# A change to a kernel

A Trainium2 kernel in raw Bass. Each change is traced through the code before it is run; then its result is given, and at the end why.

## The inputs

From the reference program:

~~~python
D_MODEL = 1024
BATCH = 1
SEQ = 256
DEPTH = 2
DEC_BATCH = 1
DEC_SEQ = 512
PAST_LEN = 128
N_MEM = 256
HY_WIDTH = 512
HY_CONV = 3
HY_EMB = 33
HY_BANDS = (HY_EMB - 1) // 2
HY_ORDER = 64
HY_DECAY_TARGET = 1e-2
HY_FAST_PCT = 0.3
HY_SLOW_PCT = 1.5
SSM_WIDTH = 512
SSM_HEAD_DIM = 64
SSM_HEADS = SSM_WIDTH // SSM_HEAD_DIM
SSM_GROUPS = 2
SSM_STATE = 128
SSM_CONV = 5
SSM_CHUNK = 128
BC_WIDTH = SSM_GROUPS * SSM_STATE
XBC_WIDTH = SSM_WIDTH + 2 * BC_WIDTH
MIX_WIDTH = HY_WIDTH + SSM_WIDTH
IN_WIDTH = 3 * HY_WIDTH + SSM_WIDTH + XBC_WIDTH + 2 * SSM_HEADS
XA_HEADS = 4
XA_HEAD_DIM = D_MODEL // XA_HEADS
D_FF = 4 * D_MODEL
EPS = 1e-5
kernel_name = "hyena_ssd_parallel_encoder"
f32 = jnp.float32
~~~

The reference program's inputs, by name, type and shape:

~~~text
x_prompt: float32 [1, 256, 1024]
x_sample: float32 [1, 512, 1024]
mem_prompt: float32 [1, 256, 1024]
mem_sample: float32 [1, 256, 1024]
norm_mix: float32 [2, 1024]
w_in: float32 [2, 1024, 3088]
hy_conv_w: float32 [2, 3, 1536]
hy_conv_b: float32 [2, 1536]
hy_fw1: float32 [2, 33, 64]
hy_fb1: float32 [2, 64]
hy_fw2: float32 [2, 64, 64]
hy_fb2: float32 [2, 64]
hy_fw3: float32 [2, 64, 1024]
hy_fb3: float32 [2, 1024]
hy_sin_freq: float32 [2, 64]
hy_bias: float32 [2, 512]
hy_norm: float32 [2, 512]
ssm_conv_w: float32 [2, 5, 1024]
ssm_conv_b: float32 [2, 1024]
ssm_dt_bias: float32 [2, 2, 8]
ssm_A_log: float32 [2, 2, 8]
ssm_D: float32 [2, 8]
ssm_norm: float32 [2, 512]
w_out: float32 [2, 1024, 1024]
norm_xattn: float32 [2, 1024]
norm_mem: float32 [2, 1024]
w_q: float32 [2, 1024, 1024]
w_kv: float32 [2, 1024, 2048]
w_o: float32 [2, 1024, 1024]
norm_mlp: float32 [2, 1024]
w_up: float32 [2, 1024, 4096]
w_down: float32 [2, 4096, 1024]
norm_final: float32 [1024]
~~~

## The kernel

This version passes the check below. Parts that the changes do not touch are left out, as marked.

~~~python
from contextlib import ExitStack
import numpy as np
import concourse.bass as bass
from concourse import mybir
F32 = mybir.dt.float32
F32R = mybir.dt.float32r
ALU = mybir.AluOpType
ACT = mybir.ActivationFunctionType
AX = mybir.AxisListType
P = 128
DEPTH = 2
D = 1024
KT = D // P
LP, LS = 256, 512
T = LP + LS
TT = T // P
NMEM = 256
M2 = 2 * NMEM
HY = 512
# ... lines 20 to 24 left out
QUARTERS = 4
# ... lines 26 to 28 left out
SEGS = ((0, LP), (LP, T))
C_IN, C_GATE, C_OUT, C_V0, C_K, C_V1, C_Q, C_O, C_MLP = 0, 20, 24, 32, 36, 44, 48, 56, 64
CH = C_MLP + 16 * QUARTERS
AHEAD = 2
T_IN, T_OUT, T_K, T_Q, T_O, T_MLP = 0, 20, 28, 36, 44, 52
TILES = T_MLP + 64
N_FEAT, N_WIN, N_FWD, N_INV = 0, 1, 4, 10
# ... lines 36 to 64 left out
    def link(self, ins):
        ins.then_inc(self.sem, 1)
        self.n += 1
        self.eng.wait_ge(self.sem, self.base + self.n)
def build_trunk(nc, xT, memT, wstream, dft, fw3, params, consts, yT):
    ctx = ExitStack()
    with ctx:
        def sem(name):
            return ctx.enter_context(nc.semaphore(name))
        BASE = 16512
        TB = 4 * KT * T
        oX, oA, oB = BASE, BASE + TB, BASE + 3 * TB
# ... lines 77 to 80 left out
        def place(name, shape, off, dt=F32):
            return nc.alloc_sbuf_tensor_at(name, shape, dt, offset=off)
# ... lines 83 to 89 left out
        X = place("X", [P, KT, T], oX)
        A_hi, A_lo = place("A_hi", [P, KT, T], oA, F32R), place("A_lo", [P, KT, T], oA + TB, F32R)
        B_hi, B_lo = place("B_hi", [P, KT, T], oB, F32R), place("B_lo", [P, KT, T], oB + TB, F32R)
        raw = place("raw", [P, AHEAD, D], oRAW)
        whi, wlo = place("whi", [P, 2, D], oHI, F32R), place("wlo", [P, 2, D], oLO, F32R)
# ... lines 95 to 97 left out
        rbc = small("rbc", [P, T])
        acc = small("acc", [P, T + 6])
        sq = small("sq", [P, T + 6])
        rmem_bc = small("rmem_bc", [P, M2])
        stat = small("stat", [P, 4, 8])
        rcol, rmem = small("rcol", [P, 8]), small("rmem", [P, 4])
# ... lines 104 to 106 left out
        oE = at[0]
        oRING = oE + 24576 + 4 * 3104
# ... lines 109 to 111 left out
        ysum = place("ysum", [P, TT, SSM], oB + 24576)
        xsf = place("xsf", [P, 4, T], oB + 36864)
        expd = [place(f"expd{i}", [P, 4, P], oB + 36864 + 2048 * i) for i in range(4)]
        wmat = [place(f"wmat{i}", [P, 4, P], oB + 36864 + 8192 + 2048 * i) for i in range(2)]
        gate = place("gate", [P, TT, SSM], oB + 36864)
        bcf = place("bcf", [P, 4, T], oE)
        pad = [place(f"pad{i}", [P, 774], oE + 24576 + 3104 * i) for i in range(2)]
# ... lines 119 to 124 stand in the diff
        ident_r = place("ident_r", [P, P], oRING + 6144, F32R)
# ... lines 126 to 133 stand in the diff
        xtok = place("xtok", [P, TT, SSM], oE + 12288)
        btok = place("btok", [P, TT, GROUPS, P], oRING)
        hst = place("hst", [P, 2, SSM], oE + 24576)
        xw = [place(f"xw{i}", [P, SSM], oE + 24576 + 4096 + 2048 * i) for i in range(2)]
        tmp = place("tmp", [P, SSM], oRING + 6144)
        ysf = place("ysf", [P, 4, T], oE + 12288)
        yh_sq = [sq, place("yh_sq1", [P, T], oA + 7 * 3072), place("yh_sq2", [P, T], oA + 6 * 3072), rbc]
# ... lines 141 to 148 left out
        qfa = place("qfa", [P, 5, T], oA + 32768)
        qfb = place("qfb", [P, 3, T], oE)
        prob = [place(f"prob{i}", [P, TT, NMEM], oE + 9216 + 6144 * i) for i in range(2)]
        probT = [place(f"probT{i}", [P, 2, T], oE + 21504 + 6144 * i) for i in range(2)]
        relu = [place(f"relu{i}", [P, T], oE + 3072 * i) for i in range(2)]
        hidf = [place(f"hidf{i}", [P, T], oE + 6144 + 3072 * i) for i in range(2)]
        outs = place("outs", [P, KT, T], oB)
# ... lines 156 to 170 stand in the diff
            o = CONST[name]
            return cst[:, o + a:o + b]
        def par_(name, i=0, n=1, rows=P):
            o = PAR[name] + i
            return par[0:rows, o:o + n]
# ... lines 176 to 179 left out
        raw_in = [sem(f"raw_in{i}") for i in range(AHEAD)]
# ... lines 181 to 183 left out
        hi_done, neg_done, chunk_used = sem("hi_done"), sem("neg_done"), sem("chunk_used")
        half_used = sem("half_used")
        lo_in = [[sem(f"lo_in{s}_{h}") for h in range(2)] for s in range(2)]
        psum_free = sem("psum_free")
# ... lines 188 to 190 left out
        xg_mix, xg_att, xg_mlp = sem("xg_mix"), sem("xg_att"), sem("xg_mlp")
# ... lines 192 to 200 left out
        fk_mm, fold_h, fold_z = sem("filter_dft"), sem("filters_folded"), sem("z_folded")
        q_cp, itab_in = sem("odd_part_copied"), sem("inverse_tables_in")
        dt_abs, dt_ex = sem("dt_abs"), sem("dt_exp")
        z_t, z_c = sem("z_turned"), sem("z_copied")
        fw_mm, k_cp, nyq, bank_f = sem("forward_dft"), sem("k_copied"), sem("nyquist_copied"), sem("spectrum_done")
        nyq_mm, alt_r = sem("nyquist"), sem("tiles_summed")
        inv_mm, yh_r, yh_s, yh_a = sem("inverse_dft"), sem("hyena_y"), sem("hyena_square"), sem("hyena_acc")
        yh_n, yh_hi, y_rdy = sem("hyena_scaled"), sem("hyena_hi"), sem("mixer_ready")
# ... lines 209 to 215 left out
        yg_r, yg_s, ys_v, ys_q, ys_r, ys_n, ys_t, ys_c, ys_hi = (sem(n) for n in (
# ... lines 217 to 223 left out
        NORMS = 5
# ... lines 225 to 233 left out
        TILE_ORDER = (0, 1, 4, 5, 2, 3)
        Z_TILES = (((3, 5), (2, 4)), ((3, 5), (2, 4)), ((0,), (1,)), ((1,), (0,)), ((2,), (5,)), ((4,), (3,)))
        K_BANKS, S_BANK, O_BANK = ((MB[0], MB[1]), (MB[2], MB[3])), MB[0], MB[1]
# ... lines 237 to 247 left out
        def _(sp):
# ... lines 249 to 254 left out
            sp.dma_start(par[:, :], params[0]).then_inc(s_par, 16)
            def chunks(L, first, number):
                with sp.Fori(0, number // AHEAD) as i:
                    for s in range(AHEAD):
                        c = L * CH + i * AHEAD + (first + s)
                        sp.wait_ge(hi_done, c * 2 + 2)
                        sp.dma_start(raw[:, s, :], wstream[c + AHEAD]).then_inc(raw_in[s], 16)
            with sp.Fori(0, DEPTH) as L:
                sp.dma_start(ring[0:33, 0, 0:T], dft[N_FEAT][0:33, 0:T]).then_inc(ring_in[0], 16)
                chunks(L, 0, C_GATE + 2)
                sp.wait_ge(psum_free, L * TILES + 20 + 2)
                sp.dma_start(fw3_fwd, fw3[L][0:66, 0:HY]).then_inc(fw3_in, 16)
                sp.dma_start(fw3_bwd, fw3[L][0:66, HY:D]).then_inc(fw3_in, 16)
                sp.dma_start(acc[64:66, 0:T], dft[N_FEAT][64:66, 0:T]).then_inc(fw3_in, 16)
                for k in range(2):
                    c = L * CH + C_GATE + 2 + k
                    if k == 1:
                        sp.wait_ge(chunk_used, L * CH + (C_GATE + 2))
                        for n in range(3):
                            sp.dma_start(win[:, n, :], dft[N_WIN + n]).then_inc(win_in, 16)
                    sp.wait_ge(hi_done, c * 2 + 2)
                    sp.dma_start(raw[:, k, :], wstream[c + AHEAD]).then_inc(raw_in[k], 16)
                for n in range(N_FWD, N_INV):
                    u = n - 2
                    if n == N_FWD:
                        sp.wait_ge(off_add, L * 8 + 8)
                    elif u in (N_FWD, N_FWD + 1, N_FWD + 3):
                        sp.wait_ge(fk_mm, L * 12 + (2, 4, None, 8)[u - N_FWD])
                    elif u == N_FWD + 2:
# ... lines 284 to 290 stand in the diff
                    c = L * CH + C_OUT + k
# ... lines 292 to 298 stand in the diff
                chunks(L, C_V0, CH - C_V0)
                sp.wait_ge(xg_mix, L * KT + 2 * KT)
                sp.dma_start(par[:, :], params[L + 1]).then_inc(s_par, 16)
            for k in range(KT):
                sp.wait_ge(out_r, k + 1)
                sp.dma_start(yT[k * P:(k + 1) * P, :], outs[:, k, :]).then_inc(out_done, 16)
            sp.wait_ge(out_done, KT * 16)
        @block.gpsimd
        def _(pool):
            for c in range(DEPTH * CH):
# ... lines 309 to 329 stand in the diff
                act.wait_ge(acc_step, sq_n + 1)
                act.activation(sq[:, 0:T], X[:, m, :], ACT.Square).then_inc(sq_done, 1)
            def std(value, cols=TT, load=False):
                if load:
                    act.preload_act_table(ACT.Sqrt)
                act.wait_ge(st_var, value)
                act.activation(stat[:, 1, 0:cols], stat[:, 0, 0:cols], ACT.Sqrt).then_inc(st_std, 1)
            for m in range(KT):
                if m in (0, 2):
                    act.wait_ge(raw_in[m // 2], 16)
# ... lines 340 to 344 left out
                act.activation(A_hi[:, m, :], X[:, m, :], ACT.Copy, scale=c_("g_first", m, m + 1)).then_inc(g_hi, 1)
            for m in range(KT):
                act.activation(x_sq[:, m, :], X[:, m, :], ACT.Square).then_inc(pre_sq, 1)
            with act.Fori(0, DEPTH) as L:
                act.wait_ge(s_par, L * 16 + 16)
                act.activation(wdt_hi[:, :], par_("wdt", 0, 128), ACT.Copy).then_inc(wdt_h, 1)
                act.activation(negA[:, :], par_("alog", 0, 16), ACT.Exp).then_inc(wdt_h, 1)
                for j in range(20):
                    high_part(L, C_IN + j)
                    if j == 8:
                        act.wait_ge(cum_t, L + 1)
                        act.activation(cumT[:, :, :], MB[2][:, 128:384].rearrange("p (d l) -> p d l", d=2),
                                       ACT.Copy).then_inc(cum_hi, 1)
# ... lines 358 to 381 left out
                    if j >= 8:
# ... lines 383 to 386 left out
                        act.activation(cbs[:, n % 2, :], MB[0][:, 0:P], ACT.Copy).then_inc(cb_c, 1)
                        t, g = n // 2, n % 2
                        for d in range(2):
                            for h in range(4):
                                ins = act.activation(expd[2 * (n % 2) + d][:, h, :], MB[2 + d][:, h * P:(h + 1) * P], ACT.Exp,
                                                     bias=ncum[:, d, t, 4 * g + h:4 * g + h + 1])
                            ins.then_inc(ssd_e, 1)
                def copy_b(i):
                    act.wait_ge(x_t, L * 9 + (7 + i))
                    act.activation(btok[:, 2 * i:2 * i + 2, :, :], B_BANKS[i].rearrange("p (t g n) -> p t g n", t=2, g=2),
                                   ACT.Copy).then_inc(x_c, 1)
                def first_state(s):
                    act.wait_ge(st_mm, L * 8 + (s + 1))
                    act.activation(hst[:, STEPS[s][0], :], S_BANK, ACT.Copy).then_inc(h_up, 1)
                def gates(t):
                    if t < TT - 1:
                        act.wait_ge(gate_mm, L * (TT - 1) + (t + 1))
                    else:
                        act.wait_ge(chunk_used, L * CH + (C_GATE + 4))
                    act.activation(gate[:, t, :], gate_bank(t), ACT.Silu, scale=rcol[:, t:t + 1]).then_inc(gate_ev, 1)
                def copy_z(t):
                    act.wait_ge(z_t, L * TT + t + 1)
# ... lines 409 to 415 stand in the diff
                    act.wait_ge(ys_t, L * TT + t + 1)
# ... lines 417 to 425 stand in the diff
                for i in range(3):
                    copy_b(i)
                first_state(0)
                first_state(1)
                high_part(L, C_GATE + 1)
                high_part(L, C_GATE + 2)
# ... lines 432 to 462 left out
                copy_y(2)
                copy_y(3)
                act.wait_ge(nyq_mm, L + 1)
                act.activation(acc[0:1, 0:HY], GB[2][0:1, :], ACT.Copy).then_inc(nyq, 1)
# ... lines 467 to 478 stand in the diff
                        copy_odd(1, q_sample, INV_SAMPLE)
                    for j in range(4):
                        act.wait_ge(yh_r, L * 8 + (n + j + 1))
                        act.activation(yh_sq[j][:, a:b], yf[:, j, a:b], ACT.Square).then_inc(yh_s, 1)
                std(L * NORMS + 2)
                for j in range(4):
# ... lines 485 to 491 stand in the diff
                    if m >= 2:
                        act.wait_ge(mem_s, L * KT + (m - 1))
                    act.activation(mem_sq[:, m % 2, :], mraw[:, m % 2, :], ACT.Square).then_inc(mem_q, 1)
                for m in range(16):
                    high_part(L, C_V0 + m)
                    if m in (3, 15):
                        h = m // 15
                        if h == 0:
                            std(L * NORMS + 3, 4)
                            act.wait_ge(st_rc, L * NORMS + 3)
                        for t in range(4):
                            act.activation(vt[:, t, h * 512:(h + 1) * 512], MB[t], ACT.Copy,
                                           scale=rmem[:, t:t + 1]).then_inc(v_ev, 1)
                def exps(h):
                    for i in range(3):
# ... lines 507 to 509 left out
                        for t in (2 * i, 2 * i + 1):
                            act.activation(prob[h % 2][:, t, :], sc_bank(t), ACT.Exp, bias=stat[:, 2, t:t + 1],
                                           scale=1.0 / 16.0, accum_out=stat[:, 3, t:t + 1]).then_inc(p_exp, 1)
# ... lines 513 to 599 left out
        def _(pe):
            mm, turn = pe.matmul, pe.transpose
            def three(out, a_hi, a_lo, b_hi, b_lo, start, stop):
                mm(out, a_hi, b_hi, start=start, stop=False)
                mm(out, a_hi, b_lo, start=False, stop=False)
                return mm(out, a_lo, b_hi, start=False, stop=stop)
# ... lines 606 to 612 stand in the diff
                    if k in (0, 4):
                        half_in(c, slot, k // 4)
                    if hook is not None and k in (hook_at or (4,)):
                        hook()
# ... lines 617 to 625 stand in the diff
                    if k == 3:
                        last.then_inc(half_used, 1)
                if ks[1] == KT:
                    last.then_inc(chunk_used, 1)
            def stat_sum(cols=TT, squares=acc, bank=MB[0]):
                for t in range(cols):
                    last = mm(bank[:, t:t + 1], squares[:, t * P:(t + 1) * P], c_("ones", 0, 1), start=True, stop=True)
                last.then_inc(st_sum, 1)
            def stat_bcast(value, r, cols=TT, dst=M[1][:, 256:1024]):
                pe.wait_ge(st_rc, value)
                for t in range(cols):
                    last = mm(dst[:, t * P:(t + 1) * P], r[:, t:t + 1].to_broadcast([P, P]), ident,
                              start=True, stop=True)
                last.then_inc(st_bc, 1)
            pe.wait_ge(s_cst, 16)
            with pe.Fori(0, DEPTH) as L:
# ... lines 642 to 668 left out
                for a, b in SEGS:
                    for k in range(KT):
                        w_hi, w_lo = (w[:, k * 16:(k + 1) * 16] for w in (wdt_hi, wdt_lo))
# ... lines 672 to 768 left out
                def turn_z(t):
# ... lines 770 to 780 left out
                    last.then_inc(z_t, 1)
# ... lines 782 to 793 left out
                def nyquist():
                    pe.wait_ge(alt_r, L * 2 + 2)
                    for b, total in ((2, sq), (3, rbc)):
                        last = mm(GB[b][0:1, :], c_("alt", 0, 1), total[:, 0:HY], start=True, stop=True)
                    last.then_inc(nyq_mm, 1)
                def table(n):
                    pe.wait_ge(ring_in[n % 2], ring_value(L, n))
                    return ring[:, n % 2, :]
                def filter_dft(j, tab, t0, nt, part):
                    if j >= 2:
# ... lines 804 to 810 stand in the diff
                        pe.wait_ge(bank_f, L * 6 + (j - 1))
                    elif j == 1:
                        pe.wait_ge(nyq, L * 2 + 2)
                    for part in range(2):
                        tiles = Z_TILES[j][part]
                        for i, t in enumerate(tiles):
                            o = (part * len(tiles) + i) * P
                            last = mm(Z_BANKS[j % 2][part], tab[:, o:o + P], ztok[:, t, :], start=(i == 0),
                                      stop=(i == len(tiles) - 1))
                    last.then_inc(fw_mm, 1)
                def turn_y(t):
# ... lines 822 to 824 left out
                    if t >= 2:
                        pe.wait_ge(ys_c, L * TT + (t - 1))
                    for j in range(4):
                        last = turn(Y_BANKS[t % 2][:, j * P:(j + 1) * P], ysum[:, t, j * P:(j + 1) * P], ident)
                    last.then_inc(ys_t, 1)
                tab = table(N_FWD)
# ... lines 831 to 834 left out
                tab = table(N_FWD + 1)
# ... lines 836 to 842 left out
                turn_y(4)
                turn_y(5)
                tab = table(N_FWD + 2)
                pe.wait_ge(ys_c, L * TT + TT)
# ... lines 847 to 902 stand in the diff
                        for kk in range(2):
                            half_in(L * CH + c, c % 2, kk)
                            k = 2 * i + kk
                            if h == 0:
# ... lines 907 to 918 left out
                pe.wait_ge(psum_free, L * TILES + T_K + 2)
# ... lines 920 to 925 left out
                for j in range(8):
                    hook = (lambda: stat_bcast(L * NORMS + 4, rcol)) if j == 1 else None
# ... lines 928 to 969 left out
                def up(c, t, first):
                    for m in range(8):
                        hook = (lambda: stat_bcast(L * NORMS + 5, rcol)) if first and m == 1 else None
# ... lines 973 to 988 left out
        def _(dve):
            ch = Chain(dve, v_step)
            link = ch.link
            tt, ts, stt = dve.tensor_tensor, dve.tensor_scalar, dve.scalar_tensor_tensor
            def f(ap):
                return ap.bitcast(F32)
            def variance(value, cols=TT, scale=1.0 / D, bank=MB[0]):
                dve.wait_ge(st_sum, value)
                ts(stat[:, 0, 0:cols], bank[:, 0:cols], scale, EPS, ALU.mult, ALU.add).then_inc(st_var, 1)
            def one_over(value, r, cols=TT):
                dve.wait_ge(st_std, value)
                dve.reciprocal(r[:, 0:cols], stat[:, 1, 0:cols]).then_inc(st_rc, 1)
                dve.wait_ge(st_rc, value)
            def spread(value, dst, src=M[1][:, 256:1024]):
                dve.tensor_copy(dst[:, 0:src.shape[1]], src).then_inc(st_rbc, 1)
# ... lines 1004 to 1009 left out
            def add_square(n, m):
                dve.wait_ge(sq_done, n + 1)
                if m == 0:
                    dve.tensor_copy(acc[:, 0:T], sq[:, 0:T]).then_inc(acc_step, 1)
                else:
                    tt(acc[:, 0:T], acc[:, 0:T], sq[:, 0:T], ALU.add).then_inc(acc_step, 1)
                dve.wait_ge(acc_step, n + 2)
# ... lines 1017 to 1023 stand in the diff
                dve.wait_ge(g_hi, n_hi + 1)
                stt(out=dst[1][:, m, :], in0=X[:, m, :], scalar=gain, in1=f(dst[0][:, m, :]),
                    op0=ALU.mult, op1=ALU.subtract).then_inc(ready, 1)
                add_square(n_sq, m)
            dve.memset(stat[:, 0, :], 0.0).then_inc(psum_free, 1)
            dve.memset(stat[:, 1, :], 0.0).then_inc(psum_free, 1)
            dve.wait_ge(psum_free, 2)
            dve.wait_ge(s_cst, 16)
            for m in range(KT):
                dve.wait_ge(g_hi, m + 1)
                stt(out=A_lo[:, m, :], in0=X[:, m, :], scalar=c_("g_first", m, m + 1), in1=f(A_hi[:, m, :]),
                    op0=ALU.mult, op1=ALU.subtract).then_inc(xg_mix, 1)
            for m in range(1, KT):
                dve.wait_ge(pre_sq, m + 1)
                ins = tt(acc[:, 0:T], x_sq[:, 0, :] if m == 1 else acc[:, 0:T], x_sq[:, m, :], ALU.add)
                if m < KT - 1:
                    link(ins)
                else:
                    ins.then_inc(acc_step, 1)
                    dve.wait_ge(acc_step, 1)
            start = ch.n
            with dve.Fori(0, DEPTH) as L:
                ch.base = L * V_LAYER
                dve.wait_ge(wdt_h, L * 2 + 2)
                tt(wdt_lo[:, :], par_("wdt", 0, 128), f(wdt_hi[:, :]), ALU.subtract).then_inc(wdt_l, 1)
# ... lines 1049 to 1052 left out
                def conv(j, i, taps, w, bias, dst, unpadded=None):
                    dve.wait_ge(chunk_used, L * CH + (j + 1))
# ... lines 1055 to 1058 left out
                    n, first = T + 2, 2 - taps // 2
                    link(ts(dst[:, 0:n], p[:, first:first + n], w(0), bias, ALU.mult, ALU.add))
                    for k in range(1, taps):
# ... lines 1062 to 1066 left out
                        ins = stt(out=dst[:, 0:n], in0=p[:, first + k:first + k + n], scalar=w(k), in1=dst[:, 0:n],
# ... lines 1068 to 1132 left out
                for d in range(2):
                    ins = tt(dA[:, d, :, :], dt_[:, d, :, :],
# ... lines 1135 to 1186 left out
                def pair(a, b):
                    link(tt(a, a, b, ALU.add))
                    return stt(out=b, in0=b, scalar=-2.0, in1=a, op0=ALU.mult, op1=ALU.add)
# ... lines 1190 to 1197 left out
                def update(s):
# ... lines 1199 to 1201 left out
                    if s not in STARTS:
                        link(tt(heads(h), heads(h), over(dec[:, d, t, :], HEADS, 64), ALU.mult))
                        tt(h, h, S_BANK, ALU.add).then_inc(h_up, 1)
                        dve.wait_ge(h_up, L * 8 + (s + 1))
                def take_off(s):
# ... lines 1207 to 1210 left out
                    tt(ysum[:, t, :], ysum[:, t, :], tmp[:, :], ALU.add).then_inc(off_add, 1)
# ... lines 1212 to 1220 left out
                pair(zp[:, :, 0, :], zp[:, :, 1, ::-1]).then_inc(fold_z, 1)
                dve.wait_ge(fw3_in, L * 48 + 48)
                tt(fw3_sum, fw3_fwd, fw3_bwd, ALU.add).then_inc(fw3_r, 1)
                dve.wait_ge(fw3_r, L * 2 + 1)
                tt(fw3_dif, fw3_fwd, fw3_bwd, ALU.subtract).then_inc(fw3_r, 1)
# ... lines 1226 to 1229 left out
                    if s >= 1:
                        take_off(s - 1)
                take_off(NS - 1)
                for i, t in enumerate((2, 3, 4, 5, 0, 1)):
                    dve.wait_ge(f_mm, L * 8 + (3 + i))
# ... lines 1235 to 1260 stand in the diff
                        link(dve.memset(im[0:1, :], 0.0))
                    link(tt(w, bk[0], re, ALU.mult))
                    if tile in (2, 4):
                        r = 32 * (tile // 2 - 1)
                        link(dve.tensor_copy(re[0:1, :], acc[r:r + 1, 0:HY]))
                    link(tt(v, bk[1], re, ALU.mult))
                    link(tt(re, bk[1], im, ALU.mult))
                    link(tt(re, w, re, ALU.subtract))
                    link(tt(im, bk[0], im, ALU.mult))
# ... lines 1270 to 1276 stand in the diff
                def hyena(a, b, banks, odd, n):
                    half = (b - a) // 2
                    for j in range(4):
                        z = yf[:, j, a:b]
                        dve.wait_ge(q_cp, L * 8 + ((j // 2 + 1) * 2 if n == 0 else n + j + 1))
                        link(tt(z[:, 0:half], banks[j][:, 0:half], odd[:, j, :], ALU.add))
                        link(tt(z[:, 2 * half - 1:half - 1:-1], banks[j][:, 0:half], odd[:, j, :], ALU.subtract))
                        tt(z, z, x0f[:, j, a:b], ALU.mult).then_inc(yh_r, 1)
                        if n and j >= 2:
                            hyena_sum(a, b, n, j - 1)
                def hyena_sum(a, b, n, j):
                    dve.wait_ge(yh_s, L * 8 + (n + j + 1))
                    ins = tt(acc[:, a:b], yh_sq[0][:, a:b] if j == 1 else acc[:, a:b], yh_sq[j][:, a:b], ALU.add)
                    if j < 3:
# ... lines 1291 to 1312 stand in the diff
                    stt(out=yf[:, j, :], in0=yf[:, j, :], scalar=par_("hnorm", j), in1=M[1][:, 256:1024],
                        op0=ALU.mult, op1=ALU.mult).then_inc(yh_n, 1)
                scaled(0)
                for j in range(4):
                    if j + 1 < 4:
                        scaled(j + 1)
# ... lines 1319 to 1325 stand in the diff
                        dve.tensor_copy(mem_acc[:, :], mem_sq[:, 0, :]).then_inc(mem_s, 1)
                    else:
                        tt(mem_acc[:, :], mem_acc[:, :], mem_sq[:, m % 2, :], ALU.add).then_inc(mem_s, 1)
                    dve.wait_ge(mem_s, L * KT + (m + 1))
                    dve.wait_ge(m_hid, L * KT + (m + 1))
                    stt(out=m_lo[:, m, :], in0=mraw[:, m % 2, :], scalar=par_("g_mem", m), in1=f(m_hi[:, m, :]),
                        op0=ALU.mult, op1=ALU.subtract).then_inc(m_lod, 1)
                variance(L * NORMS + 3, 4, 1.0 / D, GB[0])
                one_over(L * NORMS + 3, rmem, 4)
                dve.wait_ge(st_bc, L * NORMS + 3)
                spread(L * 4 + 2, rmem_bc, GB[0])
                for j in range(8):
                    dve.wait_ge(chunk_used, L * CH + (C_K + j + 1))
                    tt(kf[:, j, :], G[j % 2][:, 512:1024], rmem_bc[:, :], ALU.mult).then_inc(psum_free, 1)
# ... lines 1340 to 1420 left out
def parameters(i):
# ... lines 1422 to 1424 left out
    def cols(v):
# ... lines 1426 to 1470 left out
def dft_stream():
# ... lines 1472 to 1475 left out
    for length, t0 in ((LP, 0), (LS, 2)):
# ... lines 1477 to 1484 left out
        low, high = np.log(1e-2) / 1.5, np.log(1e-2) / 0.3
# ... lines 1486 to 1492 left out
    for length in (LS, LP):
        nt, half = length // P, length // 2
# ... lines 1495 to 1558 left out
~~~

## The check

Each version is built for the chip and then run in the instruction-level simulator with its race detector on. The run must end, and the outputs must be finite and agree with the reference within bounds. A version can fail by a data race, a semaphore race, a deadlock, NaN or inf, wrong values, a read of memory that it has not written, or a refusal by the build. The simulator fills memory that was never written with NaN and refuses most reads of bytes that still belong to an earlier tile. The race detector takes semaphore waits and drains, with what follows from them, as order. Queue order serves between TensorE's matmuls and transposes, except in the row-tile case below; on another engine it does not order a compute instruction's write after an earlier compute instruction's read, whatever the distance. It also counts as data races, when nothing orders them, two engines on one PSUM bank and 32-partition quadrant, reads included; two matmuls from different row tiles of one tiling mode into one bank and quadrant; and two Pool instructions in which different Q7 cores both read or both write the same 16 partitions, the cores being counted from each operand's start partition. A wait on an engine's compute instruction covers its earlier compute instructions. Most reads of SBUF or PSUM bytes last written under another tensor's name are refused, padding included.

## Change 1, to the kernel above

~~~diff
--- before.py
+++ after.py
@@ -119,6 +119,7 @@
         tap = [place(f"tap{i}", [P, 774], oE + 24576 + 6208 + 3104 * i) for i in range(2)]
         ztok = place("ztok", [P, TT, HY], oE + 24576)
         ring = place("ring", [P, 2, D], oRING)
+        wxh, wxl = place("wxh", [P, 512], oRING, F32R), place("wxl", [P, 512], oRING + 2048, F32R)
         cum2 = place("cum2", [P, 2, P], oRING)
         cumT = place("cumT", [P, 2, P], oRING + 1024, F32R)
         wide = place("wide", [P, 2, 4, P], oRING + 2048, F32R)
@@ -126,8 +127,8 @@
         mask_r = place("mask_r", [P, 2, P], oRING + 6656, F32R)
         group_r = place("group_r", [P, 12], oRING + 7680, F32R)
         ncum = place("ncum", [P, 2, TT, HEADS], oRING + 7744)
-        hpm = place("hpm", [P, TT, 2, HY], oA)
-        spec = place("spec", [P, 6, 2, HY], oA + 24576)
+        hpa, hpb = place("hpa", [P, 3, 2, HY], oA + 12288), place("hpb", [P, 3, 2, HY], oE)
+        spa, spb = place("spa", [P, 3, 2, HY], oA + 36864), place("spb", [P, 3, 2, HY], oB)
         win = place("win", [P, 3, D], oA + 24576)
         fw3_fwd, fw3_bwd = rbc[0:66, 0:HY], sq[0:66, 256:256 + HY]
         fw3_sum, fw3_dif = rmem_bc[0:66, 0:HY], rbc[0:66, 0:HY]
@@ -156,15 +157,20 @@
         mem_sq = place("mem_sq", [P, 2, M2], oRING)
         mem_acc = place("mem_acc", [P, M2], oRING + 4096)
         x_sq = place("x_sq", [P, KT, T], oB)
-        q_sample = place("q_sample", [P, 4, LS // 2], oA + 12288)
-        q_prompt = place("q_prompt", [P, 4, LP // 2], oA + 16384)
-        itab = place("itab", [P, 3, D], oB)
+        q_sample = place("q_sample", [P, 4, LS // 2], oE)
+        q_prompt = place("q_prompt", [P, 4, LP // 2], oE + 4096)
+        itab = place("itab", [P, 3, D], oB + 24576)
         yf = place("yf", [P, 4, T], oB + 36864)
         def q_at(j):
             return qfa[:, j, :] if j < 5 else qfb[:, j - 5, :]
+        def hp(t, part):
+            return (hpa, hpb)[t in (1, 4, 5)][:, (2, 2, 0, 1, 0, 1)[t], part, :]
+        def sp_(tile, part):
+            return (spa, spb)[tile in (2, 3, 5)][:, (0, 1, 0, 1, 2, 2)[tile], part, :]
         xa, xb, xm = (A_hi, A_lo), (B_hi, B_lo), (m_hi, m_lo)
         G = [ctx.enter_context(nc.psum_tensor(f"G{i}", [P, 1024], F32)) for i in range(2)]
         M = [ctx.enter_context(nc.psum_tensor(f"M{i}", [P, 1024], F32)) for i in range(2)]
+        PS, OUT_BANKS = (G[0], G[1], M[0]), (0, 1, 2, 1, 0, 1, 0, 1)
         MB = [M[0][:, 0:512], M[0][:, 512:1024], M[1][:, 0:512], M[1][:, 512:1024]]
         GB = [G[0][:, 0:512], G[0][:, 512:1024], G[1][:, 0:512], G[1][:, 512:1024]]
         def c_(name, a=0, b=P):
@@ -284,7 +290,7 @@
                         sp.wait_ge(fw_mm, L * 6 + 2)
                     sp.dma_start(ring[:, n % 2, :], dft[n]).then_inc(ring_in[n % 2], 16)
                     if n == N_FWD + 3:
-                        sp.wait_ge(z_t, L * TT + TT)
+                        sp.wait_ge(ys_t, L * TT + TT)
                         for i in range(3):
                             sp.dma_start(itab[:, i, :], dft[N_INV + i]).then_inc(itab_in, 16)
                 for k in range(KT):
@@ -292,7 +298,7 @@
                     sp.wait_ge(hi_done, c * 2 + 2)
                     sp.dma_start(raw[:, k % AHEAD, :], wstream[c + AHEAD]).then_inc(raw_in[k % AHEAD], 16)
                     if k < 2:
-                        sp.wait_ge(y_rdy, L * 8 + 4)
+                        sp.wait_ge(fw_mm, L * 6 + 6)
                     else:
                         sp.wait_ge(m_lod, L * KT + k - 1)
                     sp.dma_start(mraw[:, k % 2, :], memT[k * P:(k + 1) * P, :]).then_inc(mem_in[k % 2], 16)
@@ -309,21 +315,22 @@
                 for h in range(2):
                     part = slice(h * 512, (h + 1) * 512)
                     pool.wait_ge(neg_done, 2 * c + h + 1)
-                    pool.dma_start(wlo[:, c % 2, part], wstream[c][:, part],
+                    low = wxl[:, :] if c % CH == C_OUT + 2 and h == 0 else wlo[:, c % 2, part]
+                    pool.dma_start(low, wstream[c][:, part],
                                    accum_op=ALU.add).then_inc(lo_in[c % 2][h], 16)
         @block.scalar
         def _(act):
-            def split(s, c=None):
-                for h in range(2):
+            def split(s, c=None, halves=(0, 1)):
+                for h in halves:
                     part = slice(h * 512, (h + 1) * 512)
                     if c is not None:
                         act.wait_ge((half_used, chunk_used)[h], c + 1)
                     act.activation(wlo[:, s, part], raw[:, s, part], ACT.Copy, scale=-1.0).then_inc(neg_done, 1)
                     act.activation(whi[:, s, part], raw[:, s, part], ACT.Copy).then_inc(hi_done, 1)
-            def high_part(L, c):
+            def high_part(L, c, halves=(0, 1)):
                 s = (c + 2) % AHEAD
                 act.wait_ge(raw_in[s], L * (CH // AHEAD * 16) + 16 * ((c + 2) // AHEAD + 1))
-                split(s, L * CH + c)
+                split(s, L * CH + c, halves)
             def gained(m, ready, dst_hi, gain, sq_n):
                 act.wait_ge(*ready)
                 act.activation(dst_hi[:, m, :], X[:, m, :], ACT.Copy, scale=gain).then_inc(g_hi, 1)
@@ -409,7 +416,7 @@
                     act.activation(ztok[:, t, :], MB[t % 4], ACT.Copy).then_inc(z_c, 1)
                 def copy_k(j, part):
                     act.wait_ge(fk_mm, L * 12 + (2 * j + part + 1))
-                    act.activation(spec[:, TILE_ORDER[j], part, :], K_BANKS[j % 2][part], ACT.Copy).then_inc(k_cp, 1)
+                    act.activation(sp_(TILE_ORDER[j], part), K_BANKS[j % 2][part], ACT.Copy).then_inc(k_cp, 1)
                 def scale_y(t):
                     act.activation(ysum[:, t, :], ysum[:, t, :], ACT.Copy, scale=stat[:, 2, t:t + 1]).then_inc(ys_n, 1)
                 def copy_y(t):
@@ -417,9 +424,12 @@
                     act.activation(ysf[:, :, t * P:(t + 1) * P], Y_BANKS[t % 2].rearrange("p (j t) -> p j t", j=4),
                                    ACT.Copy).then_inc(ys_c, 1)
                 def copy_odd(n, dst, banks):
-                    act.wait_ge(inv_mm, L * 5 + (3, 5)[n])
                     half = dst.shape[2]
                     for j in range(4):
+                        if n:
+                            act.wait_ge(inv_mm, L * 8 + (5 + j))
+                        elif j == 0:
+                            act.wait_ge(inv_mm, L * 8 + 2)
                         act.activation(dst[:, j, :], banks[j][:, half:2 * half], ACT.Copy).then_inc(q_cp, 1)
                 act.preload_act_table(ACT.Silu)
                 high_part(L, C_GATE)
@@ -467,12 +477,16 @@
                 act.activation(acc[32:33, 0:HY], GB[3][0:1, :], ACT.Copy).then_inc(nyq, 1)
                 copy_y(4)
                 copy_y(5)
+                act.wait_ge(ys_c, L * TT + TT)
+                for j in range(4):
+                    act.activation(A_hi[:, j, :], ysf[:, j, :], ACT.Copy, scale=par_("snorm", j)).then_inc(ys_hi, 1)
                 for j in range(2, 6):
                     for part in range(2):
                         copy_k(j, part)
-                act.wait_ge(ys_c, L * TT + TT)
-                for j in range(4):
-                    act.activation(A_hi[:, j, :], ysf[:, j, :], ACT.Copy, scale=par_("snorm", j)).then_inc(ys_hi, 1)
+                act.wait_ge(raw_in[0], L * (CH // AHEAD * 16) + 16 * ((C_OUT + 2) // AHEAD + 1))
+                act.wait_ge(lo_in[0][0], L * (CH * 8) + (C_OUT * 8 + 16))
+                act.activation(wxl[:, :], raw[:, 0, 0:512], ACT.Copy, scale=-1.0).then_inc(neg_done, 1)
+                act.activation(wxh[:, :], raw[:, 0, 0:512], ACT.Copy).then_inc(hi_done, 1)
                 copy_odd(0, q_prompt, INV_PROMPT)
                 for n, (a, b) in ((0, SEGS[0]), (4, SEGS[1])):
                     if n:
@@ -485,7 +499,7 @@
                     act.wait_ge(yh_n, L * 4 + j + 1)
                     act.activation(A_hi[:, 4 + j, :], yf[:, j, :], ACT.Copy).then_inc(yh_hi, 1)
                 for m in range(KT):
-                    high_part(L, C_OUT + m)
+                    high_part(L, C_OUT + m, (1,) if m == 0 else (0, 1))
                     gained(m, (psum_free, L * TILES + (T_OUT + m + 3)), B_hi, par_("g_xa", m), L * 24 + m)
                     act.wait_ge(mem_in[m % 2], L * 64 + 16 * (m // 2 + 1))
                     act.activation(m_hi[:, m, :], mraw[:, m % 2, :], ACT.Copy, scale=par_("g_mem", m)).then_inc(m_hid, 1)
@@ -606,7 +620,7 @@
             def half_in(c, s, h):
                 pe.wait_ge(hi_done, c * 2 + (h + 1))
                 pe.wait_ge(lo_in[s][h], c * 8 + (16 - 8 * s))
-            def tile(c, slot, t, tp, src, ready=None, hook=None, cols=SEGS, ks=(0, KT), hook_at=None):
+            def tile(c, slot, t, tp, src, ready=None, hook=None, cols=SEGS, ks=(0, KT), hook_at=None, aside=False):
                 if ks[0] == 0:
                     pe.wait_ge(psum_free, t + 1)
                 for k in range(*ks):
@@ -617,9 +631,11 @@
                     if ready is not None:
                         pe.wait_ge(ready[0], ready[1] + (k + 1))
                     w_hi, w_lo = (w[:, slot, k * P:(k + 1) * P] for w in (whi, wlo))
+                    if aside:
+                        w_hi, w_lo = (w[:, k * P:(k + 1) * P] for w in (wxh, wxl))
                     for w, parts in ((w_hi, src), (w_lo, src[:1])):
                         for a, b in cols:
-                            out = G[tp][:, 256 + a:256 + b] if len(cols) == 2 else G[tp][:, 512:1024]
+                            out = PS[tp][:, 256 + a:256 + b] if len(cols) == 2 else PS[tp][:, 512:1024]
                             for p in parts:
                                 last = mm(out, w, p[:, k, a:b], start=(k == 0 and w is w_hi and p is parts[0]),
                                           stop=(k == KT - 1 and w is w_lo))
@@ -804,7 +820,7 @@
                         pe.wait_ge(k_cp, L * 12 + (2 * j - 3 + part))
                     for t in range(nt):
                         o = (part * nt + t) * P
-                        last = mm(K_BANKS[j % 2][part], tab[:, o:o + P], hpm[:, t0 + t, part, :], start=(t == 0), stop=(t == nt - 1))
+                        last = mm(K_BANKS[j % 2][part], tab[:, o:o + P], hp(t0 + t, part), start=(t == 0), stop=(t == nt - 1))
                     last.then_inc(fk_mm, 1)
                 def z_dft(j, tab):
                     if j >= 2:
@@ -847,56 +863,67 @@
                 z_dft(0, tab[:, 0:512])
                 z_dft(1, tab[:, 512:1024])
                 tab = table(N_FWD + 3)
-                for j in (2, 3):
-                    for part in range(2):
-                        filter_dft(j, tab[:, (j - 2) * 512:(j - 1) * 512], 0, 2, part)
-                tab = table(N_FWD + 4)
-                z_dft(2, tab[:, 0:256])
-                z_dft(3, tab[:, 256:512])
+                for part in range(2):
+                    filter_dft(2, tab[:, 0:512], 0, 2, part)
+                tab_z = table(N_FWD + 4)
+                z_dft(2, tab_z[:, 0:256])
+                for part in range(2):
+                    filter_dft(3, tab[:, 512:1024], 0, 2, part)
+                z_dft(3, tab_z[:, 256:512])
                 pe.wait_ge(fold_h, L + 1)
                 for part in range(2):
-                    filter_dft(4, tab[:, 512:1024], 2, 2, part)
-                tab_z = table(N_FWD + 5)
+                    filter_dft(4, tab_z[:, 512:1024], 2, 2, part)
+                tab = table(N_FWD + 5)
+                z_dft(4, tab[:, 512:768])
                 for part in range(2):
-                    filter_dft(5, tab_z[:, 0:512], 4, 2, part)
-                z_dft(4, tab_z[:, 512:768])
-                z_dft(5, tab_z[:, 768:1024])
+                    filter_dft(5, tab[:, 0:512], 4, 2, part)
+                z_dft(5, tab[:, 768:1024])
                 def inverse_sample(i, tab):
                     for jj in range(4):
                         for part in range(2):
                             sine = part == 0 if i < 2 else part == 1
                             last = mm(INV_SAMPLE[jj][:, part * 256:(part + 1) * 256],
-                                      spec[:, i, int(sine), jj * P:(jj + 1) * P], tab[:, part * 256:(part + 1) * 256],
+                                      sp_(i, int(sine))[:, jj * P:(jj + 1) * P], tab[:, part * 256:(part + 1) * 256],
                                       start=(i == 0 and part == 0), stop=(i == 3 and part == 1))
-                    last.then_inc(inv_mm, 1)
+                        if i == 3 or jj == 3:
+                            last.then_inc(inv_mm, 1)
                 pe.wait_ge(itab_in, L * 48 + 48)
                 pe.wait_ge(k_cp, L * 12 + 12)
                 inverse_sample(0, itab[:, 0, 0:512])
-                inverse_sample(1, itab[:, 0, 512:1024])
                 pe.wait_ge(bank_f, L * 6 + 5)
                 for jj in range(4):
                     for part in range(2):
                         for i in range(2):
                             o = (2 * part + i) * P
                             last = mm(INV_PROMPT[jj][:, part * P:(part + 1) * P],
-                                      spec[:, 4 + i, int(part != i), jj * P:(jj + 1) * P], itab[:, 2, o:o + P],
+                                      sp_(4 + i, int(part != i))[:, jj * P:(jj + 1) * P], itab[:, 2, o:o + P],
                                       start=(i == 0), stop=(i == 1))
                 last.then_inc(inv_mm, 1)
+                inverse_sample(1, itab[:, 0, 512:1024])
                 inverse_sample(2, itab[:, 1, 0:512])
                 pe.wait_ge(bank_f, L * 6 + 6)
                 inverse_sample(3, itab[:, 1, 512:1024])
-                first = [(L * CH + C_OUT + s, s, L * TILES + T_OUT + s, s, xa) for s in range(2)]
+                def out_tile(m, ks, ready=None, hook=None, hook_at=None):
+                    t = L * TILES + (T_OUT + (m if m > 2 else min(m, 1)))
+                    tile(L * CH + (C_OUT + m), m % 2, t, OUT_BANKS[m], xa, ready, hook, SEGS, ks, hook_at, m == 2 and ks[0] == 0)
+                steps_out = iter((0, 1))
+                def hyena_stat():
+                    if next(steps_out) == 0:
+                        pe.wait_ge(yh_a, L * 2 + 2)
+                        stat_sum(TT, acc, MB[2])
+                    else:
+                        stat_bcast(L * NORMS + 2, rcol)
                 pe.wait_ge(yh_r, L * 8 + 4)
-                tile(*first[0], (y_rdy, L * 8), None, SEGS, (0, 4))
-                tile(*first[1], None, None, SEGS, (0, 4))
-                pe.wait_ge(yh_a, L * 2 + 2)
-                stat_sum()
-                stat_bcast(L * NORMS + 2, rcol)
-                tile(*first[0], (y_rdy, L * 8), None, SEGS, (4, 8))
-                tile(*first[1], None, None, SEGS, (4, 8))
-                with pe.Fori(1, KT // 2) as i:
-                    for s in range(2):
-                        tile(L * CH + i * 2 + (C_OUT + s), s, L * TILES + i * 2 + (T_OUT + s), s, xa)
+                out_tile(0, (0, 4), (y_rdy, L * 8))
+                out_tile(1, (0, 4))
+                hyena_stat()
+                pe.wait_ge(yh_r, L * 8 + 6)
+                out_tile(2, (0, 4), None, hyena_stat, (2,))
+                out_tile(0, (4, 8), (y_rdy, L * 8))
+                out_tile(1, (4, 8))
+                out_tile(2, (4, 8))
+                for m in range(3, KT):
+                    out_tile(m, (0, 8))
                 def values(h):
                     for i in range(4):
                         c = (C_V0, C_V1)[h] + i
@@ -1017,7 +1044,7 @@
             def residual(c, t, tp, m, dst=None, gain=None, ready=None, n_hi=None, n_sq=None):
                 dve.wait_ge(chunk_used, c + 1)
                 dve.wait_ge(psum_free, t + 2)
-                tt(X[:, m, :], X[:, m, :], G[tp][:, 256:1024], ALU.add).then_inc(psum_free, 1)
+                tt(X[:, m, :], X[:, m, :], PS[tp][:, 256:1024], ALU.add).then_inc(psum_free, 1)
                 if dst is None:
                     return
                 dve.wait_ge(psum_free, t + 3)
@@ -1235,26 +1262,27 @@
                     if i == 0:
                         dve.wait_ge(win_in, L * 48 + 48)
                     part = win[:, i // 2, (i % 2) * HY:(i % 2 + 1) * HY]
-                    ins = tt(hpm[:, t, :, :], G[1 - i % 2][:, :].rearrange("p (a b) -> p a b", a=2),
+                    both = (hpa, hpb)[t in (1, 4, 5)][:, (2, 2, 0, 1, 0, 1)[t], :, :]
+                    ins = tt(both, G[1 - i % 2][:, :].rearrange("p (a b) -> p a b", a=2),
                              part.rearrange("p (a b) -> p a b", a=1).to_broadcast([P, 2, HY]), ALU.mult)
                     if t in (0, 2):
                         link(ins)
-                        ins = tt(hpm[0:1, t, 0, :], hpm[0:1, t, 0, :], hpm[0:1, t, 1, :], ALU.add)
+                        ins = tt(hp(t, 0)[0:1, :], hp(t, 0)[0:1, :], hp(t, 1)[0:1, :], ALU.add)
                     ins.then_inc(f_h, 1)
                     dve.wait_ge(gate_ev, L * TT + (i + 1))
                     tt(ysum[:, i, :], ysum[:, i, :], gate[:, i, :], ALU.mult).then_inc(yg_r, 1)
                 dve.wait_ge(f_h, L * TT + TT)
-                link(tt(sq[:, 0:HY], hpm[:, 2, 0, :], hpm[:, 3, 0, :], ALU.add))
-                link(tt(sq[:, 0:HY], sq[:, 0:HY], hpm[:, 4, 0, :], ALU.add))
-                tt(sq[:, 0:HY], sq[:, 0:HY], hpm[:, 5, 0, :], ALU.add).then_inc(alt_r, 1)
-                tt(rbc[:, 0:HY], hpm[:, 0, 0, :], hpm[:, 1, 0, :], ALU.add).then_inc(alt_r, 1)
+                link(tt(sq[:, 0:HY], hp(2, 0), hp(3, 0), ALU.add))
+                link(tt(sq[:, 0:HY], sq[:, 0:HY], hp(4, 0), ALU.add))
+                tt(sq[:, 0:HY], sq[:, 0:HY], hp(5, 0), ALU.add).then_inc(alt_r, 1)
+                tt(rbc[:, 0:HY], hp(0, 0), hp(1, 0), ALU.add).then_inc(alt_r, 1)
                 dve.wait_ge(yg_s, L * TT + TT)
                 ts(stat[:, 3, 0:TT], stat[:, 2, 0:TT], 1.0 / SSM, EPS, ALU.mult, ALU.add).then_inc(ys_v, 1)
                 dve.wait_ge(ys_q, L + 1)
                 dve.reciprocal(stat[:, 2, 0:TT], stat[:, 1, 0:TT]).then_inc(ys_r, 1)
                 def spectrum(j):
                     bk, tile = Z_BANKS[j % 2], TILE_ORDER[j]
-                    re, im, v, w = spec[:, tile, 0, :], spec[:, tile, 1, :], rbc[:, 0:HY], sq[:, 0:HY]
+                    re, im, v, w = sp_(tile, 0), sp_(tile, 1), rbc[:, 0:HY], sq[:, 0:HY]
                     dve.wait_ge(fw_mm, L * 6 + (j + 1))
                     dve.wait_ge(k_cp, L * 12 + (2 * j + 2))
                     if tile in (2, 4):
@@ -1270,7 +1298,11 @@
                     tt(im, im, v, ALU.add).then_inc(bank_f, 1)
                     dve.wait_ge(bank_f, L * 6 + (j + 1))
                 dve.wait_ge(fk_mm, L * 12 + 4)
-                pair(hpm[:, 2:4, :, :], hpm[:, 4:6, :, :]).then_inc(fold_h, 1)
+                pair(hpa[:, 0:2, :, :], hpb[:, 0:2, :, :]).then_inc(fold_h, 1)
+                for j in range(4):
+                    dve.wait_ge(ys_hi, L * 4 + (j + 1))
+                    stt(out=A_lo[:, j, :], in0=ysf[:, j, :], scalar=par_("snorm", j), in1=f(A_hi[:, j, :]),
+                        op0=ALU.mult, op1=ALU.subtract).then_inc(y_rdy, 1)
                 dve.wait_ge(nyq, L * 2 + 2)
                 for j in range(6):
                     spectrum(j)
@@ -1291,22 +1323,12 @@
                         link(ins)
                     else:
                         ins.then_inc(yh_a, 1)
-                def low_y(j):
-                    dve.wait_ge(ys_hi, L * 4 + (j + 1))
-                    stt(out=A_lo[:, j, :], in0=ysf[:, j, :], scalar=par_("snorm", j), in1=f(A_hi[:, j, :]),
-                        op0=ALU.mult, op1=ALU.subtract).then_inc(y_rdy, 1)
-                dve.wait_ge(inv_mm, L * 5 + 2)
-                low_y(0)
-                low_y(1)
                 hyena(0, LP, INV_PROMPT, q_prompt, 0)
-                dve.wait_ge(inv_mm, L * 5 + 4)
-                low_y(2)
-                low_y(3)
                 for j in range(1, 4):
                     hyena_sum(0, LP, 0, j)
                 hyena(LP, T, INV_SAMPLE, q_sample, 4)
                 hyena_sum(LP, T, 4, 3)
-                variance(L * NORMS + 2, TT, 1.0 / HY)
+                variance(L * NORMS + 2, TT, 1.0 / HY, MB[2])
                 one_over(L * NORMS + 2, rcol)
                 dve.wait_ge(st_bc, L * NORMS + 2)
                 def scaled(j):
@@ -1319,7 +1341,7 @@
                     dve.wait_ge(yh_hi, L * 4 + (j + 1))
                     tt(A_lo[:, 4 + j, :], yf[:, j, :], f(A_hi[:, 4 + j, :]), ALU.subtract).then_inc(y_rdy, 1)
                 for m in range(KT):
-                    residual(L * CH + (C_OUT + m), L * TILES + (T_OUT + m), m % 2, m, xb, par_("g_xa", m), xg_att,
+                    residual(L * CH + (C_OUT + m), L * TILES + (T_OUT + m), OUT_BANKS[m], m, xb, par_("g_xa", m), xg_att,
                              L * 24 + (8 + m), L * 24 + m)
                     dve.wait_ge(mem_q, L * KT + (m + 1))
                     if m == 0:
~~~

### Trace

1. Hunks in order.
 - Placement: wxh/wxl at oRING, 2048 bytes each. hpm becomes hpa (oA+12288) and hpb (oE); spec becomes spa (oA+36864) and spb (oB). q_sample and q_prompt move to oE, itab to oB+24576. PS and OUT_BANKS appear.
 - SP: itab now waits ys_t, and the first two mraw loads wait fw_mm 6.
 - Pool: chunk C_OUT+2 half 0 goes to wxl.
 - ACT: split takes halves, copy_odd uses new inv_mm values, the ys_hi copies move before copy_k 2..5, and an aside split is added.
 - PE: the aside weights, PS, the DFT order, the inverse order, inv_mm counts, and three output tiles open together.
 - DVE: hp/sp_ indexing, low_y moved after fold_h, variance on MB[2], residual banks.

2. Bytes. TB is 24576. hpa covers oA+12288..24576 (A_hi 4..7), win oA+24576..36864 (A_lo 0..3), spa oA+36864..49152 (A_lo 4..7). spb covers oB..+12288, itab oB+24576..36864 (ysum), yf above it. hpb covers oE..+12288 (bcf), and ysf starts where hpb ends. A_hi 0..3 and A_lo 0..3 are therefore clear of hp and sp, which permits early low_y.

3. Index maps. hp: t=0→hpa2, 1→hpb2, 2→hpa0, 3→hpa1, 4→hpb0, 5→hpb1. `pair(hpa[:, 0:2...], hpb[:, 0:2...])` pairs 2,3 with 4,5 as before. sp_: 0→spa0, 1→spa1, 4→spa2, 2→spb0, 3→spb1, 5→spb2. No slot is doubled.

4. Does hpb overwrite a live bcf? The first hpb write is i=2, after `take_off(NS - 1)`, so the SSD products are consumed. Does hpa at i=0 hit A_hi tiles 4 and 5 that the gate matmuls read? The old i=0 wrote bytes 8192..12288 and old i=1 wrote these same tiles. The gate matmuls are left out, as is where they stand against f_mm 3; the printed lines show no conflict, but this is a residual doubt.

5. Is win read before A_lo 0..3 replaces it? DVE reads win before `dve.wait_ge(f_h, L * TT + TT)`, and the low_y writes come later. spb's first ACT write is j=3 (tile 5), after fk_mm 7, behind the z turns and z_dft(2) on PE. The old itab was also written at oB once z_t was full. Closed.

6. itab over ysum: SP waits ys_t TT, the last PE read of ysum. Can SP stall there? turn_y(4) and (5) precede table(N_FWD+2), whose DMA is already issued, and need nothing from N_FWD+4. No cycle.

7. Ring slots. Table 8 (N_FWD+4) enters slot 0 after fw_mm 2, when table 6's readers are done. Table 9 enters slot 1 after fk_mm 8, which PE reaches after filter 3, so both readers of table 7 are finished. Table 9 is read for z4, filter 5 and z5, with columns 512:768, 0:512 and 768:1024 as before.

8. Forward DFT cycle check. z_dft(2) waits bank_f 1; spectrum(0) now follows low_y, which waits ys_hi. ACT makes ys_hi right after copy_y(5), before any copy_k that needs filter 2, and PE has already issued turn_y(5). Filter 4 waits k_cp 5 and 6 (j=2 copies), filter 5 waits 7 and 8, z4 waits bank_f 3, z5 waits bank_f 4. Each needs only earlier work. fold_h waits fk_mm 4, and filters 2 and 3 use t=0,1, outside the pair.

9. mraw: its place is left out. fw_mm 6 follows every ztok read. Since PE passed bank_f 1 before z2, and spectrum(0) follows all four low_y, fw_mm 6 also implies y_rdy 4, the old condition. What the old condition additionally implied was inverse progress (inv_mm 4). An mraw inside oE..+6144 would collide with q, but its place is not shown; nothing printed makes that fault.

10. Aside weights. wxh and wxl lie in ring slot 0. The last slot 0 readers are z3 and filter 4; ACT reaches the aside split after copy_k(5,1), which waits fk_mm 12. raw: chunk 26 is loaded in SP's k=0 pass after hi_done 50; ACT waits 16*(26//2+1)=224, equal to high_part's value. SP reaches it needing only fk_mm 8. Closed.

11. Semaphore ambiguity on lo_in[0][0]: chunk 24 ends at 208, chunk 26 at 224. Pool may now issue 26 before PE consumes 24, so could partial counts mix? ACT waits 24*8+16=208 before the neg_done that releases Pool. The Trainium skill says only the full 16 means landed and warns of two DMAs sharing a semaphore in flight; this wait prevents that.

12. Half accounting. The aside makes neg_done and hi_done 53; `high_part(L, C_OUT + m, (1,) if m == 0 ...)` makes 54 after chunk_used 25. SP reloads raw 0 at hi_done 54. PE's first half of tile 2 waits 53 and 224; its second half waits 54, after tile 0 was finished. half_used rises 25, 26, 27 for tiles 0, 1, 2. At m=2 the wait is 27, when both wlo's chunk 24 half and wxl are done with.

13. mem_sq overlays wxh/wxl. ACT writes it at m=0 after psum_free from residual(0), which waits chunk_used 25; PE issued tile 2's first half before that increment. Closed.

14. Inverse counts. sample 0 gives 1, prompt 2, sample 1 gives 3, sample 2 gives 4, sample 3 gives 5..8: total 8. copy_odd(0) waits 2, copy_odd(1) waits 5+j. Tile 1 is covered by the bank_f waits, tile 2 (j=4) by bank_f 5, tile 3 by 6. DVE's removed inv_mm waits guarded low_y's A_lo 0..3 writes over the old spec, which sp is now clear of; the hyena reads are ordered by q_cp.

15. Output PSUM. Tile 2 in M[0] waits yh_r 6; PE had also waited yh_a 2, after all hyena reads. stat_sum writes MB[2], DVE reads it, stat_bcast writes M[1] after st_rc: never M[0]. With psum_free starting at 2, tile 2 borrows T_OUT+1 (wait 22), satisfied by the 20 input tiles. m=3 in G[1] waits 24, so m=0,1 are evacuated; m=4 in G[0] waits 25; m=5 waits 26, so m=3 is out; m=6 and m=7 likewise. Does tile 2 need y_rdy? PE already waited 1..4 in tile 0, and 8 before tile 2's second half.

16. hyena_stat runs twice per trace: the direct call sums, the hook at k==2 broadcasts. Tile 0's second half waits y_rdy 5, which needs st_bc, already issued. No cycle.

17. Late overlays: yh_sq1 and yh_sq2 cover hpa, whose PE readers precede inv_mm; A_lo 4..7 over spa is written after q_cp 8; B_hi and B_lo over spb and itab follow chunk_used. All ordered.

18. No fault was found. The riskiest access is the early accumulate into wxl sharing lo_in[0][0], closed by `act.wait_ge(lo_in[0][0], L * (CH * 8) + (C_OUT * 8 + 16))`. What remains open is the unseen mraw place and gate order. The forecast is a pass.

Verdict before the run: it passes the check (chance of passing: 80 in 100).

### Result

The version passed the check. It also gave the right result on a Trainium2 chip.

## Why change 1 passed

A near version failed with a data race:

~~~text
RaceCondition: Single-core race (core 0)
READ(ztok_91) without proper synchronization with prior op WRITE(mraw_118) that updates mem_in1 to 16, but this READ only waited on mem_in1 >= 0. The prior op is SDMA packets on HWDGE queue of SP (qSPDynamicHW) engines 0,1,2,3,4,5,6,7,8,9,10,11,12,13,14,15 (#51 on engine 0).
Prior Instruction I-307 :  SP DMACopy wait:S[mixer_ready]>=R[SP_tmp_290] out=[dt.float32@mraw_118_set+512:[[1024, 128], [1, 512]]] in=[dt.float32@memT_set+65536:[[512, 128], [1, 512]]] queue=qSPDynamicHW mode=Copy oob_is_err=True cce_op=AluOpType.bypass single_packet=False ant_dge_precooked=True  update:S[mem_in1]+=16
[cut]
~~~

From that version to this one (the hunks that bear on the fault; 8 others are left out):

~~~diff
--- before.py
+++ after.py
@@ -298,5 +299,5 @@
                     sp.dma_start(raw[:, k % AHEAD, :], wstream[c + AHEAD]).then_inc(raw_in[k % AHEAD], 16)
                     if k < 2:
-                        sp.wait_ge(y_rdy, L * 8 + 4)
+                        sp.wait_ge(fw_mm, L * 6 + 6)
                     else:
                         sp.wait_ge(m_lod, L * KT + k - 1)
~~~

The riskiest place is the reload of `mraw`. The message shows that `mraw` lies over `ztok`.

In the kernel before change 1, `low_y(2)` and `low_y(3)` waited `inv_mm, L * 5 + 4`, so `y_rdy` 4 came after every forward DFT. Change 1 puts the `A_lo` writes right after `fold_h`, ahead of `spectrum(0)`. `y_rdy` 4 can now arrive while `z_dft` still has `ztok` tiles to read.

The near version already has that early order, since under the old one `y_rdy` 4 would have followed every read of `ztok`, but SP still waits `y_rdy, L * 8 + 4`. Its message names the DMA into `mraw` guarded by `mixer_ready` and a READ of `ztok` that waited only on `mem_in1 >= 0`. The reader is likely a `z_dft` matmul; the instruction is cut.

This version waits `sp.wait_ge(fw_mm, L * 6 + 6)`. The sixth increment follows `z_dft(5, ...)`, the last read of `ztok`, and a wait on an engine's compute instruction covers its earlier compute instructions.

The deciding rule, from the check and the message, is that a DMA's write over bytes that another engine's compute instructions still have to read must be ordered after those reads, by waits or drains or what follows from them. The simulator and the chip run both passed.

The trace in hindsight. The forecast was right. Step 9 decided it: "fw_mm 6 follows every ztok read". It rested on a left-out line for the place of `mraw`; the message now puts `mraw` over `ztok`. As `mraw` holds 4096 bytes per partition and `ztok` starts at oE+24576, it cannot reach q at oE to oE+6144, so that doubt is settled.

Step 10 is false in "needing only fk_mm 8": SP has also waited `ys_t, L * TT + TT` and `fw_mm, L * 6 + 2`. PE passes both before fk_mm 8, so its conclusion stands.

Step 4 left the order of the gate matmuls to unprinted lines; the pass reports no race there. Step 18 ranked the `wxl` accumulate as riskiest, while the near version failed at `mraw`.

To carry over. When a producer is moved earlier, check each wait on its semaphore that also served as proof that an overlaid buffer was no longer read, and tie that wait to the last reader instead.
